# MoE expert loop: auxiliary work (scatter, placement, gather, gate spreading, final scale) split into a per-slot step schedule between the weight matmuls

A Trainium2 kernel in Tile, reviewed for correctness before it was run.

## The reference

~~~python
import jax, jax.numpy as jnp
from jax import lax
import numpy as np
D_MODEL = 2048
BATCH = 1
SEQ = 256
DEPTH = 1
CHUNK = 64
HEAD_DIM = 64
D_MIX = D_MODEL
N_HEADS_A = (D_MIX // 2) // HEAD_DIM
N_KV_A = N_HEADS_A // 4
WINDOW = 128
N_PREV_A = WINDOW // CHUNK
N_HEADS_B = (D_MIX // 2) // HEAD_DIM
N_PREV_B = 8
REL_CLIP = 128
N_REL = 2 * REL_CLIP + 1
DA_Q = N_HEADS_A * HEAD_DIM
DA_KV = N_KV_A * HEAD_DIM
DB = N_HEADS_B * HEAD_DIM
D_IN = DA_Q + 2 * DA_KV + 3 * DB
N_GROUPS = 4
EXPERTS_PER_GROUP = 8
N_EXPERTS = N_GROUPS * EXPERTS_PER_GROUP
TOP_K_INNER = 2
D_EXPERT = D_MODEL // 4
EPS = 1e-6
NEG_INF = -1e30
kernel_name = "hybrid_chunk_swa_relbias_hiermoe"
def rms_norm(x, g):
    xf = x.astype(jnp.float32)
    y = xf * lax.rsqrt(jnp.mean(xf * xf, axis=-1, keepdims=True) + EPS)
    return (y * g.astype(jnp.float32)).astype(x.dtype)
def modulate(h, shift, scale):
    return h * (1 + scale[:, None, :]) + shift[:, None, :]
def alibi_slopes(n_heads):
    return jnp.exp2(-8.0 * jnp.arange(1, n_heads + 1, dtype=jnp.float32) / n_heads)
def chunk_band_attention(q, k, v, n_prev, bias_fn, sinks):
    b, s, hq, dh = q.shape
    hkv = k.shape[2]
    rep = hq // hkv
    n_chunks = s // CHUNK
    band = (n_prev + 1) * CHUNK
    pad = n_prev * CHUNK
    kp = jnp.pad(k, ((0, 0), (pad, 0), (0, 0), (0, 0)))
    vp = jnp.pad(v, ((0, 0), (pad, 0), (0, 0), (0, 0)))
    qc = q.reshape(b, n_chunks, CHUNK, hkv, rep, dh).transpose(1, 0, 2, 3, 4, 5)
    scale = dh ** -0.5
    def one_chunk(args):
        q_i, ci = args
        kb = lax.dynamic_slice_in_dim(kp, ci * CHUNK, band, axis=1)
        vb = lax.dynamic_slice_in_dim(vp, ci * CHUNK, band, axis=1)
        logits = jnp.einsum('bqgrd,bkgd->bgrqk', q_i, kb).astype(jnp.float32) * scale
        q_pos = ci * CHUNK + jnp.arange(CHUNK)
        k_pos = (ci - n_prev) * CHUNK + jnp.arange(band)
        rel = q_pos[:, None] - k_pos[None, :]
        logits = logits + bias_fn(rel).reshape(hkv, rep, CHUNK, band)[None]
        logits = jnp.where((k_pos >= 0)[None, None, None, None, :], logits, NEG_INF)
        m = jnp.max(logits, axis=-1, keepdims=True)
        if sinks is not None:
            sink = sinks.astype(jnp.float32).reshape(1, hkv, rep, 1, 1)
            m = jnp.maximum(m, sink)
        p = jnp.exp(logits - m)
        denom = jnp.sum(p, axis=-1, keepdims=True)
        if sinks is not None:
            denom = denom + jnp.exp(sink - m)
        probs = (p / denom).astype(v.dtype)
        return jnp.einsum('bgrqk,bkgd->bqgrd', probs, vb)
    out = lax.map(one_chunk, (qc, jnp.arange(n_chunks)))
    return out.transpose(1, 0, 2, 3, 4, 5).reshape(b, s, hq * dh)
def hier_moe(h, w_rg, b_rg, w_re, b_re, w_gate, w_up, w_down):
    t = h.reshape(-1, D_MODEL)
    n_tok = t.shape[0]
    g_logits = (t @ w_rg + b_rg).astype(jnp.float32)
    g_prob = jax.nn.softmax(g_logits, axis=-1)
    g_idx = jnp.argmax(g_logits, axis=-1)
    p_g = jnp.take_along_axis(g_prob, g_idx[:, None], axis=-1)
    e_logits = (t @ w_re + b_re).astype(jnp.float32).reshape(n_tok, N_GROUPS, EXPERTS_PER_GROUP)
    sel = jnp.take_along_axis(e_logits, g_idx[:, None, None], axis=1)[:, 0]
    top_v, top_i = lax.top_k(sel, TOP_K_INNER)
    w_sel = jax.nn.softmax(top_v, axis=-1) * p_g
    ids = g_idx[:, None] * EXPERTS_PER_GROUP + top_i
    combine = jnp.sum(jax.nn.one_hot(ids, N_EXPERTS, dtype=jnp.float32) * w_sel[..., None], axis=1)
    y = jnp.zeros((n_tok, D_MODEL), jnp.float32)
    for e in range(N_EXPERTS):
        a = jax.nn.silu(t @ w_gate[e]) * (t @ w_up[e])
        y = y + combine[:, e:e + 1] * (a @ w_down[e]).astype(jnp.float32)
    return y.astype(h.dtype).reshape(h.shape)
def setup_inputs(seed: int = 0) -> dict:
    key = jax.random.key(seed)
    ks = jax.random.split(key, 24)
    f32 = jnp.float32
    L = DEPTH
    def nrm(k, shape, s):
        return jax.random.normal(k, shape, f32) * s
    return {
        "x": nrm(ks[0], (BATCH, SEQ, D_MODEL), 1.0),
        "c": nrm(ks[1], (BATCH, D_MODEL), 1.0),
        "w_ada": nrm(ks[2], (L, D_MODEL, 6 * D_MODEL), 0.5 * D_MODEL ** -0.5),
        "b_ada": nrm(ks[3], (L, 6 * D_MODEL), 0.02),
        "g_mix": 1.0 + nrm(ks[4], (L, D_MODEL), 0.02),
        "w_in": nrm(ks[5], (L, D_MODEL, D_IN), D_MODEL ** -0.5),
        "sinks_a": nrm(ks[6], (L, N_HEADS_A), 0.5),
        "rel_bias_b": nrm(ks[7], (L, N_HEADS_B, N_REL), 0.2),
        "g_out_a": 1.0 + nrm(ks[8], (L, DA_Q), 0.02),
        "g_out_b": 1.0 + nrm(ks[9], (L, DB), 0.02),
        "w_out": nrm(ks[10], (L, D_MIX, D_MODEL), D_MIX ** -0.5),
        "g_ffn": 1.0 + nrm(ks[11], (L, D_MODEL), 0.02),
        "w_router_group": nrm(ks[12], (L, D_MODEL, N_GROUPS), D_MODEL ** -0.5),
        "b_router_group": nrm(ks[13], (L, N_GROUPS), 0.01),
        "w_router_expert": nrm(ks[14], (L, D_MODEL, N_EXPERTS), D_MODEL ** -0.5),
        "b_router_expert": nrm(ks[15], (L, N_EXPERTS), 0.01),
        "w_gate": nrm(ks[16], (L, N_EXPERTS, D_MODEL, D_EXPERT), D_MODEL ** -0.5),
        "w_up": nrm(ks[17], (L, N_EXPERTS, D_MODEL, D_EXPERT), D_MODEL ** -0.5),
        "w_down": nrm(ks[18], (L, N_EXPERTS, D_EXPERT, D_MODEL), D_EXPERT ** -0.5),
        "w_ada_final": nrm(ks[19], (D_MODEL, 2 * D_MODEL), 0.5 * D_MODEL ** -0.5),
        "b_ada_final": nrm(ks[20], (2 * D_MODEL,), 0.02),
        "g_final": 1.0 + nrm(ks[21], (D_MODEL,), 0.02),
    }
def reference(x, c, w_ada, b_ada, g_mix, w_in, sinks_a, rel_bias_b, g_out_a, g_out_b, w_out,
              g_ffn, w_router_group, b_router_group, w_router_expert, b_router_expert,
              w_gate, w_up, w_down, w_ada_final, b_ada_final, g_final):
    b, s, _ = x.shape
    c_act = jax.nn.silu(c)
    slopes = alibi_slopes(N_HEADS_A)
    for l in range(DEPTH):
        mod = c_act @ w_ada[l] + b_ada[l]
        sh1, sc1, gt1, sh2, sc2, gt2 = jnp.split(mod, 6, axis=-1)
        h = modulate(rms_norm(x, g_mix[l]), sh1, sc1)
        proj = h @ w_in[l]
        qa, ka, va, qb, kb, vb = jnp.split(
            proj, np.cumsum([DA_Q, DA_KV, DA_KV, DB, DB]).tolist(), axis=-1)
        qa = qa.reshape(b, s, N_HEADS_A, HEAD_DIM)
        ka = ka.reshape(b, s, N_KV_A, HEAD_DIM)
        va = va.reshape(b, s, N_KV_A, HEAD_DIM)
        qb = qb.reshape(b, s, N_HEADS_B, HEAD_DIM)
        kb = kb.reshape(b, s, N_HEADS_B, HEAD_DIM)
        vb = vb.reshape(b, s, N_HEADS_B, HEAD_DIM)
        def alibi_bias(rel):
            return -slopes[:, None, None] * jnp.abs(rel).astype(jnp.float32)[None]
        rb = rel_bias_b[l]
        def rel_bias(rel):
            idx = jnp.clip(rel, -REL_CLIP, REL_CLIP) + REL_CLIP
            return rb[:, idx].astype(jnp.float32)
        o_a = chunk_band_attention(qa, ka, va, N_PREV_A, alibi_bias, sinks_a[l])
        o_b = chunk_band_attention(qb, kb, vb, N_PREV_B, rel_bias, None)
        o = jnp.concatenate([rms_norm(o_a, g_out_a[l]), rms_norm(o_b, g_out_b[l])], axis=-1)
        x = x + gt1[:, None, :] * (o @ w_out[l])
        h = modulate(rms_norm(x, g_ffn[l]), sh2, sc2)
        y = hier_moe(h, w_router_group[l], b_router_group[l], w_router_expert[l],
                     b_router_expert[l], w_gate[l], w_up[l], w_down[l])
        x = x + gt2[:, None, :] * y
    modf = c_act @ w_ada_final + b_ada_final
    shf, scf = jnp.split(modf, 2, axis=-1)
    return modulate(rms_norm(x, g_final), shf, scf)
_drawn_inputs = setup_inputs
def setup_inputs(seed=0):
    import zlib
    import numpy as np
    out = dict(_drawn_inputs(seed))
    spreads = {}
    factors = {'g_mix': 7.524,
     'sinks_a': 4.817,
     'rel_bias_b': 2.797,
     'g_out_a': 8.0,
     'g_out_b': 7.481,
     'g_ffn': 5.402,
     'b_router_group': 8.0,
     'b_router_expert': 8.0,
     'g_final': 8.025,
     'b_ada_final': 2.848}
    for name, (base, spread) in spreads.items():
        noise = np.random.default_rng([zlib.crc32(name.encode()), seed]).standard_normal(out[name].shape)
        drawn = base * np.exp(spread * noise) if base else spread * noise
        out[name] = __import__('jax').numpy.asarray(drawn.astype(out[name].dtype))
    for name, factor in factors.items():
        out[name] = (out[name] * factor).astype(out[name].dtype)
    return out
~~~

## The kernel before

This version passed the check below.

Parts that the change does not touch are left out, as marked.

~~~python
import math
from contextlib import ExitStack
import concourse.bass as bass
import concourse.tile as tile
from concourse import mybir
from concourse._compat import with_exitstack
from concourse.masks import make_identity
F32 = mybir.dt.float32
I32 = mybir.dt.int32
AF = mybir.ActivationFunctionType
ALU = mybir.AluOpType
AX = mybir.AxisListType
PSUM = bass.MemoryType.PSUM
D = 2048
SEQ = 256
EPS = 1e-6
NA = 16
NB = 16
HD = 64
D_IN = 4608
NG, EPG, NE = 4, 8, 32
FE = 512
REL = 257
UW = 384
SLOTS = 32
NEG = -1e30
RING = 6
VECTOR_TILES = [3, 0, 2, 2, 2, 2, 2, 2, 2, 2, 2, 4, 2, 3, 3, 2, 2, 2, 1, 2, 2, 0]
ROW_ADA, ROW_FIN, ROW_MIX, ROW_FFN, ROW_GFIN, ROW_OA, ROW_OB = 0, 24, 32, 36, 40, 44, 46
class Ring:
# ... lines 31 to 37 left out
    def pump(self):
        while len(self.tiles) < len(self.items):
# ... lines 40 to 43 left out
            t = self.pool.tile([128, 4096], F32, tag="ring", name=f"ring{i}")[:, 0 : math.prod(shape)]
# ... lines 45 to 61 left out
def block_kernel(ctx: ExitStack, tc: tile.TileContext, a: dict):
    nc = tc.nc
    V, S, G, PE = nc.vector, nc.scalar, nc.gpsimd, nc.tensor
    ctx.enter_context(tc.manual_schedule())
    const = ctx.enter_context(tc.tile_pool(name="const", bufs=1))
    ringp = ctx.enter_context(tc.tile_pool(name="ringp", bufs=RING))
    keep = ctx.enter_context(tc.tile_pool(name="keep", bufs=1))
    small = ctx.enter_context(tc.tile_pool(name="small", bufs=2))
    ring = Ring(nc, ringp, RING)
    ada, fin = a["w_ada"], a["w_ada_final"]
    w_in, w_out = a["w_in"], a["w_out"]
    def rows(w, row, n, col, width):
        return w[row : row + 128 * n, col : col + width].rearrange("(k p) n -> p k n", p=128)
    first_quarters = []
# ... lines 76 to 115 left out
    big = keep.tile([128, 2, D], F32, name="big")
# ... lines 117 to 119 left out
    x1 = keep.tile([128, 2, D], F32, name="x1")
    S.dma_start(out=x1, in_=a["x"].rearrange("(t p) n -> p t n", p=128))
    pr = const.tile([128, 512], F32, name="pr")
# ... lines 123 to 128 left out
    sinks = const.tile([128, NA], F32, name="sinks")
    S.dma_start(out=sinks, in_=a["sinks_a"].broadcast_to([128, NA]))
    wr = const.tile([128, 16, 36], F32, name="wr")
    br = const.tile([1, 36], F32, name="br")
    S.dma_start(out=br[:, 0:4], in_=a["b_router_group"])
    S.dma_start(out=br[:, 4:36], in_=a["b_router_expert"])
    U = a["scratch"]
    ident = const.tile([128, 128], F32, name="ident")
    make_identity(nc, ident)
    ones = const.tile([128, 128], F32, name="ones")
    G.memset(ones, 1.0)
    tri = const.tile([128, 128], F32, name="tri")
    G.iota(tri, pattern=[[1, 128]], base=0, channel_multiplier=-1, allow_small_or_imprecise_dtypes=True)
    V.tensor_scalar(tri, tri, 0.0, None, op0=ALU.is_gt)
    absm = const.tile([128, 256], F32, name="absm")
# ... lines 144 to 147 left out
    slot = const.tile([128, 128], F32, name="slot")
    G.iota(slot, pattern=[[1, 128]], base=-1000, channel_multiplier=0, allow_small_or_imprecise_dtypes=True)
    first = const.tile([128, 8], F32, name="first")
    G.iota(first, pattern=[[1, 8]], base=-100, channel_multiplier=0, allow_small_or_imprecise_dtypes=True)
    def pick(r, m):
        return ident[:, r : r + 1].to_broadcast([128, m])
    def rsqrt_mean(src, scale, n, name):
        v = small.tile([128, n], F32, tag=f"rv{n}", name=f"rv_{name}")
        V.tensor_scalar(v, src, scale, EPS, op0=ALU.mult, op1=ALU.add)
        l = small.tile([128, n], F32, tag=f"rl{n}", name=f"rl_{name}")
        S.activation(l, v, AF.Sqrt)
        r = keep.tile([128, n], F32, name=f"r_{name}")
# ... lines 160 to 165 left out
    posk = keep.tile([128, 2, NE], F32, name="posk")
    comb = keep.tile([128, 2, NE], F32, name="comb")
    gsc2 = keep.tile([128, 16], F32, name="gsc2")
    sh2c = keep.tile([128, 16], F32, name="sh2c")
    R = {n: keep.tile([128, 512], F32, name=f"R_{n}") for n in ("gt2", "scf", "shf")}
    cact = keep.tile([128, 16], F32, name="cact")
    rounds = keep.tile([1, NE], I32, name="rounds")
    busy = keep.tile([1, 8], I32, name="busy")
    most = keep.tile([1, 1], I32, name="most")
    with ExitStack() as sa:
        pa = sa.enter_context(tc.tile_pool(name="pa", bufs=1))
        pa2 = sa.enter_context(tc.tile_pool(name="pa2", bufs=2))
        ps = sa.enter_context(tc.tile_pool(name="ps", bufs=2, space=PSUM))
        def bank(tag, name, bufs=2):
            return ps.tile([128, 512], F32, tag=tag, name=name, bufs=bufs)
        oT = pa.tile([128, 16, SEQ], F32, name="oT")
# ... lines 182 to 192 left out
        ce = pa.tile([128, 16], F32, name="ce")
# ... lines 194 to 201 left out
        for q in range(4):
            PE.transpose(p1[:, q * 128 : (q + 1) * 128], pr[:, q:512:4], ident)
        def columns(psum, row, n):
            return psum.rearrange("p (q r) -> p r q", q=4)[:, row : row + n, :]
        gmix = pa.tile([128, 4, 4], F32, name="gmix")
        V.tensor_copy(gmix, columns(p0, ROW_MIX, 4))
        gout = pa.tile([128, 4, 4], F32, name="gout")
        V.tensor_copy(gout, columns(p0, ROW_OA, 4))
        gffn = pa.tile([128, 4, 4], F32, name="gffn")
        V.tensor_copy(gffn, columns(p1, ROW_FFN, 4))
        bsh2 = pa.tile([128, 4, 4], F32, name="bsh2")
        V.tensor_copy(bsh2, columns(p1, ROW_ADA + 12, 4))
        bsc2 = pa.tile([128, 4, 4], F32, name="bsc2")
        V.tensor_scalar(bsc2, columns(p1, ROW_ADA + 16, 4), 1.0, None, op0=ALU.add)
        goutc = gout.rearrange("p r q -> p (r q)")
        ss = pa.tile([128, 2], F32, name="ss")
# ... lines 218 to 220 left out
        hT = pa.tile([128, 16, SEQ], F32, name="hT")
# ... lines 222 to 231 left out
        for q, (gemv, part) in enumerate(first_quarters):
# ... lines 233 to 253 left out
            for s in range(2):
# ... lines 255 to 259 left out
                col = small.tile([128, 4], F32, tag=f"mod{s}", name=f"mod{q}{s}")
# ... lines 261 to 270 left out
            for c in range(4):
                kk = 4 * q + c
                for n in range(6):
                    out = (early["qA1"] + early["kvA"])[n // 2][:, (n % 2) * 256 : (n % 2 + 1) * 256]
                    PE.matmul(
                        out, lhsT=w[:, c, n * 128 : (n + 1) * 128], rhs=hT[:, kk, :], start=kk == 0 and n % 2 == 0, stop=kk == 15,
                        skip_group_check=True,
                    )
                for t in range(2):
                    PE.matmul(
                        early["kvA"][1][:, t * 256 : (t + 1) * 256], lhsT=hT[:, kk, t * 128 : (t + 1) * 128], rhs=w[:, c, 768:1024],
                        start=kk == 0 and t == 0, stop=kk == 15, skip_group_check=True,
                    )
            ring.release(part)
        S.copy(kA.rearrange("p c n -> p (c n)"), early["kvA"][0])
        S.dma_start(out=kS[0:64], in_=kA[64:128])
        S.dma_start(out=kS[64:128], in_=kA[0:64])
# ... lines 288 to 293 left out
        crt = pa.tile([128, 36], F32, name="crt")
        def vec_step(name, k, n, idx):
            w = ring.get(idx)
            width = 4096 // n
            if k == 0:
                accs[name] = pa.tile([128, 1024], F32, tag="acc", name=f"acc_{name[0]}{name[1]}")[:, 0:width]
                V.tensor_scalar(accs[name], w[:, 0, :], cact[:, 0:1], None, op0=ALU.mult)
            acc = accs[name]
            for kk in range(n):
                if k or kk:
                    c = n * k + kk
                    V.scalar_tensor_tensor(acc, w[:, kk, :], cact[:, c : c + 1], acc, op0=ALU.mult, op1=ALU.add)
            ring.release(idx)
            if n * (k + 1) == 16:
                later.append([1, lambda: vec_finish(name)])
        def vec_finish(name):
            acc = accs.pop(name)
# ... lines 311 to 313 left out
            for J in range(n):
                q = 32 * (lead + J)
                PE.matmul(pm[q : q + 32, :], lhsT=ones[:, 0:32], rhs=acc[:, J * 512 : (J + 1) * 512], start=True, stop=name != "gt1")
                if name == "gt1":
                    PE.matmul(pm[q : q + 32, :], lhsT=pick(ROW_ADA + 8 + lead + J, 32), rhs=pr, start=False, stop=True)
            part = slice(32 * lead, 32 * (lead + n))
            r = R[{"sh2": "scf", "sc2": "shf"}.get(name, name)]
            S.copy(r[part, :], pm[part, :])
            if name in ("sh2", "sc2") and lead:
                later.append([1, lambda: perm_columns(name, r)])
        def perm_columns(name, r):
            pm = bank("m", f"pp_{name}", 1)
# ... lines 326 to 328 left out
            if name == "sh2":
                V.tensor_tensor(sh2c.rearrange("p (r q) -> p r q", q=4), cols, bsh2, op=ALU.add)
                later.append([1, router_row])
            else:
                g = gsc2.rearrange("p (r q) -> p r q", q=4)
                V.tensor_tensor(g, cols, bsc2, op=ALU.add)
                V.tensor_tensor(g, g, gffn, op=ALU.mult)
        def spread(r, dst):
            for J in range(4):
                pm = bank("m", "pm_bc", 1)
                PE.matmul(pm, lhsT=pick(32 * J, 128), rhs=r, start=True, stop=True)
                S.copy(dst[:, J * 512 : (J + 1) * 512], pm)
        def router_row():
            pm = bank("m", "pm_rr", 1)
            PE.matmul(pm[:, 0:36], lhsT=ones[0:1, 0:128], rhs=br, start=True, stop=False)
            for k in range(16):
                PE.matmul(pm[:, 0:36], lhsT=sh2c[:, k : k + 1].to_broadcast([128, 128]), rhs=wr[:, k, :], start=False, stop=k == 15)
            V.tensor_copy(crt, pm[:, 0:36])
        half = {
            "qB0": oT[:, 8:12, :], "kB1": oT[:, 12:16, :],
            "kB0": bflat[:, 1536:2560].rearrange("p (c n) -> p c n", c=4), "vB0": bflat[:, 2560:3584].rearrange("p (t n) -> p t n", t=2),
            "qB1": pa.tile([128, 4, SEQ], F32, name="qB1"), "vB1": pa.tile([128, 2, 512], F32, name="vB1"),
        }
        sq = {"A": pa.tile([128, SEQ], F32, name="sqA"), "B": pa.tile([128, SEQ], F32, name="sqB")}
# ... lines 353 to 355 left out
        def bias_B(pair):
            bt = pa2.tile([128, 2, 256], F32, tag="biasB", name=f"biasB{pair}", bufs=4)
# ... lines 358 to 361 left out
        def scores(kind, h):
            if kind == "A":
                b, kv = 64 * (h % 2), h // 4
                q, k = qA[b : b + 64, h // 2, :], (kA if kv % 2 == h % 2 else kS)[b : b + 64, kv // 2, :]
                bias = pa2.tile([128, 256], F32, tag="biasA", name=f"biasA{h}")
                G.tensor_scalar(bias, absm, -(2.0 ** (-8.0 * (h + 1) / NA)), None, op0=ALU.mult)
            else:
                i = h % 8
                b = 64 * (i % 2)
# ... lines 371 to 376 left out
            st = pa2.tile([128, 384], F32, tag="st", name=f"st{kind}{h}")
            m = small.tile([128, 2], F32, tag="mx", name=f"mx{kind}{h}")
            low = -3e38
            V.tensor_tensor_reduce(st[:, 0:128], sp[:, 0:128], bias[:, 128:256], 1.0, low, ALU.add, ALU.max, m[:, 0:1])
            V.tensor_tensor_reduce(st[:, 128:384], sp[:, 128:384], bias, 1.0, low, ALU.add, ALU.max, m[:, 1:2])
            if kind == "B" and h % 2 and h // 2 < 4:
                bias_B(h // 2 + 4)
            if kind == "A":
                V.tensor_scalar(m, m, sinks[:, h : h + 1], -1.0, op0=ALU.max, op1=ALU.mult)
            else:
                V.tensor_scalar(m, m, -1.0, None, op0=ALU.mult)
            yield
            den = small.tile([128, 2], F32, tag="den", name=f"den{kind}{h}")
            S.activation(st[:, 0:128], st[:, 0:128], AF.Exp, bias=m[:, 0:1], accum_out=den[:, 0:1])
            S.activation(st[:, 128:384], st[:, 128:384], AF.Exp, bias=m[:, 1:2], accum_out=den[:, 1:2])
            if kind == "A":
                es = small.tile([128, 2], F32, tag="es", name=f"es{h}")
# ... lines 394 to 401 left out
        def turn(kind, h):
# ... lines 403 to 406 left out
            pt = pa2.tile([128, 384], F32, tag="pt", name=f"pt{kind}{h}")
            S.copy(pt, tp[:, 0:384])
            live["T", kind, h] = pt
        def values(kind, h):
            pt = live.pop(("T", kind, h))
            c = h // 2
            b = 64 * (h % 2)
# ... lines 414 to 416 left out
            if kind == "A":
                v, col = vA, (h // 4) * 64
            else:
                v, col = half[f"vB{h // 8}"], (h % 8) * 64
            PE.matmul(op[b : b + 64, 0:256], lhsT=v[:, 0, col : col + 64], rhs=pt[:, 0:256], start=True, stop=False, skip_group_check=True)
            PE.matmul(op[b : b + 64, 128:256], lhsT=v[:, 1, col : col + 64], rhs=pt[:, 256:384], start=False, stop=True, skip_group_check=True)
            if h % 2:
                cc = c + (8 if kind == "B" else 0)
                S.activation(oT[:, cc, :], op[:, 0:256], AF.Identity, scale=goutc[:, cc : cc + 1])
                s = sq[kind]
                if c == (4 if kind == "A" else 0):
                    S.activation(s, op[:, 0:256], AF.Square)
                else:
                    s2 = pa2.tile([128, SEQ], F32, tag="sq", name=f"sq{kind}{c}", bufs=1)
                    S.activation(s2, op[:, 0:256], AF.Square)
                    G.tensor_tensor(s, s, s2, op=ALU.add)
                if h == (7 if kind == "A" else 15):
                    later.append([1, lambda: norm_o(kind)])
        def norm_o(kind):
            pm = bank("m", f"pn{kind}", 1)
            for t in range(2):
                PE.matmul(pm[:, t : t + 1], lhsT=sq[kind][:, t * 128 : (t + 1) * 128], rhs=ones[:, 0:1], start=True, stop=True)
            rO[kind] = rsqrt_mean(pm[:, 0:2], 1.0 / 1024, 2, f"o{kind}")
        ready, line, later = [], [], []
        def weave(n=1):
# ... lines 442 to 446 left out
            if not n:
                return
            batch, ready[:] = ready[:n], ready[n:]
            line.insert(0, batch)
            for depth, step in ((2, values), (1, turn)):
                if len(line) > depth:
                    for item in line[depth]:
                        step(*item)
            heads = [scores(*item) for item in batch]
            while heads:
# ... lines 457 to 460 left out
        def in_step(name, h, idx):
# ... lines 462 to 465 left out
            for s in range(2):
                for k in range(8):
                    kk = 8 * h + k
                    if name[0] == "v":
                        PE.matmul(b[s], lhsT=hT[:, kk, s * 128 : (s + 1) * 128], rhs=w[:, k, :], start=kk == 0, stop=kk == 15)
                    else:
                        for n in range(2):
                            c = 2 * s + n
                            PE.matmul(
                                b[s][:, n * 256 : (n + 1) * 256], lhsT=w[:, k, c * 128 : (c + 1) * 128], rhs=hT[:, kk, :],
                                start=kk == 0 and n == 0, stop=kk == 15, skip_group_check=True,
                            )
                if s == 1:
                    ring.release(idx)
                if h == 1:
                    if name[0] == "v":
                        S.copy(half[name][:, s, :], b[s])
                    else:
                        dst, scale = dest[name]
                        S.activation(dst[:, 2 * s : 2 * s + 2, :].rearrange("p c n -> p (c n)"), b[s], AF.Identity, scale=scale)
                weave(2 * s)
                yield
        ss2 = pa.tile([128, 2, 4], F32, name="ss2")
        def out_step(i, idx):
            w = ring.get(idx)
            kind, n = ("A", "B")[i // 4], i % 4
            sl = slice(n * 512, (n + 1) * 512)
            if i == 0:
                spread(R["gt1"], gt1bc)
            if i == 4:
                while ready or any(line) or later:
                    weave(2)
            for t in range(2):
# ... lines 499 to 501 left out
                if t == 1:
                    ring.release(idx)
                dst = hflat[:, D + t * 512 : D + (t + 1) * 512]
                V.scalar_tensor_tensor(dst, b, rO[kind][:, t : t + 1], gt1bc[:, sl], op0=ALU.mult, op1=ALU.mult)
                (G if kind == "A" else V).tensor_tensor(x1[:, t, sl], x1[:, t, sl], dst, op=ALU.add)
                if kind == "B":
                    G.tensor_copy(
                        big[:, t, sl].rearrange("q (j p) -> q j p", j=4), x1[:, t, sl].rearrange("q (p j) -> q j p", j=4)
                    )
                    S.activation(dst, x1[:, t, sl], AF.Square, accum_out=ss2[:, t, n : n + 1])
                if kind == "B" and n:
                    (router_products if t else router_turns)(n - 1)
                weave(2)
                yield
        lg = {}
        def router_turns(n):
            for c in range(2):
# ... lines 519 to 524 left out
                for j in range(2):
                    kk = 4 * n + 2 * c + j
                    if j:
                        S.activation(hh[:, j, :], tp[:, j * 256 : (j + 1) * 256], AF.Identity, scale=gsc2[:, kk : kk + 1])
                    else:
                        V.tensor_scalar(hh[:, j, :], tp[:, j * 256 : (j + 1) * 256], gsc2[:, kk : kk + 1], None, op0=ALU.mult)
        def router_products(n):
            if n == 0:
                lg["p"] = bank("v", "lg", 1)
            for c in range(2):
                hh = hflat[:, D + 1024 + c * 512 : D + 1024 + (c + 1) * 512].rearrange("p (j n) -> p j n", j=2)
                for j in range(2):
                    kk = 4 * n + 2 * c + j
                    for t in range(2):
                        PE.matmul(
                            lg["p"][:, t * 64 : t * 64 + 36], lhsT=hh[:, j, t * 128 : (t + 1) * 128], rhs=wr[:, kk, :],
                            start=kk == 0 and t == 0, stop=kk == 15, skip_group_check=True,
                        )
        for pair in range(4):
# ... lines 544 to 546 left out
        for name, h, idx, extra in order:
            step = out_step(h, idx) if name == "wo" else in_step(name, h, idx)
            for n, _ in enumerate(step):
                queue += (extra[:1], extra[1:])[n]
                while queue and not (queue[0][1] == 0 and accs):
                    vec_step(*queue.pop(0))
            if h == 1:
# ... lines 554 to 557 left out
                elif name == "kB1":
                    ready += [("B", h) for h in range(8, 16)]
        while later or queue:
            weave(0)
            while queue and not (queue[0][1] == 0 and accs):
                vec_step(*queue.pop(0))
        router_turns(3)
        router_products(3)
        def tmp(shape, name):
            return keep.tile(shape, F32, name=name)
# ... lines 568 to 571 left out
        L = tmp([128, 2, 36], "L")
# ... lines 573 to 575 left out
        def over(x, n):
            return x.unsqueeze(2).to_broadcast([128, 2, n])
        def one_hot_max(v, n, name):
            m, mask, low = tmp([128, 2], f"{name}m"), tmp([128, 2, n], f"{name}h"), tmp([128, 2], f"{name}l")
# ... lines 580 to 584 left out
            V.tensor_tensor(mask, fb, over(low, n), op=ALU.is_equal)
            return m, mask
        mg, hg = one_hot_max(gl, 4, "g")
        eg = tmp([128, 2, 4], "eg")
# ... lines 589 to 604 left out
        PE.matmul(pp[:, 0:32], lhsT=tri, rhs=sel[:, 0, :], start=True, stop=True)
        PE.matmul(pp[:, 32:64], lhsT=ones, rhs=sel[:, 0, :], start=True, stop=False)
        PE.matmul(pp[:, 32:64], lhsT=tri, rhs=sel[:, 1, :], start=False, stop=True)
        for t in range(2):
            PE.matmul(pp[0:32, 64:96], lhsT=ones[:, 0:32], rhs=sel[:, t, :], start=t == 0, stop=t == 1)
        V.scalar_tensor_tensor(posk.rearrange("p t e -> p (t e)"), sel.rearrange("p t e -> p (t e)"), -1000.0, pp[:, 0:64], op0=ALU.mult, op1=ALU.add)
        cnt = tmp([1, 32], "cnt")
        V.tensor_copy(cnt, pp[0:1, 64:96])
    pb1 = ctx.enter_context(tc.tile_pool(name="pb1", bufs=1))
    pb = ctx.enter_context(tc.tile_pool(name="pb", bufs=2))
    psb = ctx.enter_context(tc.tile_pool(name="psb", bufs=1, space=PSUM))
    def mbank(tag, name, bufs):
        return psb.tile([128, 512], F32, tag=tag, name=name, bufs=bufs)
    def spread(r, row, dst, n=4):
        for J in range(n):
            pm = mbank("m", "bc", 2)
            PE.matmul(pm, lhsT=pick(32 * J, 128), rhs=r, start=True, stop=False)
            PE.matmul(pm, lhsT=pick(row + J, 128), rhs=pr, start=False, stop=True)
            S.copy(dst[:, J * 512 : (J + 1) * 512], pm)
    def place(pk, name):
        pt = pb.tile([128, 2, 4, SLOTS], F32, tag="place", name=f"pl_{name}")
        V.tensor_tensor(
            pt, pk.unsqueeze(3).to_broadcast([128, 2, 4, SLOTS]), slot[:, 0:SLOTS].unsqueeze(1).unsqueeze(1).to_broadcast([128, 2, 4, SLOTS]), op=ALU.is_equal
        )
        pn = pb1.tile([128, 2, 128], F32, tag="placen", name=f"pn_{name}")
        for t in range(2):
            V.tensor_scalar(pn[:, t, :], pt[:, t].rearrange("p e c -> p (e c)"), r2[:, t : t + 1], None, op0=ALU.mult)
        return pt, pn
    def gather_part(xg, pn, q, name):
        pm = mbank("m", f"g{q}_{name}", 2)
        for i in range(4):
            kk = 4 * q + i
            for t in range(2):
                PE.matmul(
                    pm[:, i * 128 : (i + 1) * 128], lhsT=big[:, t, kk * 128 : (kk + 1) * 128], rhs=pn[:, t, :],
                    start=t == 0 and i == 0, stop=t == 1, skip_group_check=True,
                )
        for i in range(4):
            kk = 4 * q + i
            if i % 2:
                S.activation(xg[:, kk, :], pm[:, i * 128 : (i + 1) * 128], AF.Identity, bias=sh2c[:, kk : kk + 1], scale=gsc2[:, kk : kk + 1])
            else:
                V.tensor_scalar(
                    xg[:, kk, :], pm[:, i * 128 : (i + 1) * 128], gsc2[:, kk : kk + 1], sh2c[:, kk : kk + 1], op0=ALU.mult, op1=ALU.add
                )
    def gather(pn, name):
        xg = pb.tile([128, 16, 128], F32, tag="xg", name=f"xg_{name}")
        for q in range(4):
            gather_part(xg, pn, q, name)
        return xg
    def scatter_matrix(pt, cb, name):
        pw = pb1.tile([128, 2, 4, SLOTS], F32, tag="placew", name=f"pw_{name}")
        V.tensor_tensor(pw, pt, cb.unsqueeze(3).to_broadcast([128, 2, 4, SLOTS]), op=ALU.mult)
        return turned(pw.rearrange("p t e c -> p t (e c)"), name)
    def turned(pw, name):
        pm = mbank("m", f"sm_{name}", 2)
        for t in range(2):
            PE.transpose(pm[:, t * 128 : (t + 1) * 128], pw[:, t, :], ident)
        sm = pb.tile([128, SEQ], F32, tag="smat", name=f"smat_{name}")
        S.copy(sm, pm[:, 0:SEQ])
        return sm
    def gate_up(bankt, xg, w, J):
        for j in range(4):
            kk = 4 * J + j
            for e in range(4):
                PE.matmul(
                    bankt[32 * e : 32 * e + 32, :], lhsT=xg[:, kk, 32 * e : 32 * e + 32], rhs=w[e // 2][:, e % 2, j, :],
                    start=kk == 0, stop=kk == 15, skip_group_check=True,
                )
    def activate(gp, up, name):
        act = pb1.tile([128, 512], F32, tag="act", name=f"act_{name}")
        S.activation(act, gp, AF.Exp, scale=-1.0)
        V.tensor_scalar(act, act, 1.0, None, op0=ALU.add)
        V.reciprocal(act, act)
        V.tensor_tensor(act, act, gp, op=ALU.mult)
        V.tensor_tensor(act, act, up, op=ALU.mult)
        pm = mbank("m", f"at_{name}", 2)
        aT = pb1.tile([128, 4, 128], F32, tag="actT", name=f"actT_{name}")
        for c in range(4):
            PE.transpose(pm[:, c * 128 : (c + 1) * 128], act[:, c * 128 : (c + 1) * 128], ident)
        S.copy(aT.rearrange("p c n -> p (c n)"), pm)
        return aT
    def down(yp, aT, w, fc):
        for n, y in enumerate(yp):
            for e in range(4):
                PE.matmul(
                    y[32 * e : 32 * e + 32, :], lhsT=aT[:, fc, 32 * e : 32 * e + 32], rhs=w(e)[:, n * 512 : (n + 1) * 512],
                    start=fc == 0, stop=fc == 3, skip_group_check=True,
                )
    def gated(yp, ch, name):
        ys = pb.tile([128, 2, 512], F32, tag="ys", name=f"ys_{name}{ch}")
        for n in range(2):
            c = ch * 1024 + n * 512
            V.tensor_tensor(ys[:, n, :], yp[n], gt2bc[:, c : c + 512], op=ALU.mult)
        return ys
    def scatter(sm, ys, ch, name, last=False):
        for n in range(2):
            for t in range(2):
                pm = mbank("m", f"sc_{name}{ch}{n}{t}", 2)
                PE.matmul(pm, lhsT=sm[:, t * 128 : (t + 1) * 128], rhs=ys[:, n, :], start=True, stop=True)
                c = slice(ch * 1024 + n * 512, ch * 1024 + (n + 1) * 512)
                V.tensor_tensor(x1[:, t, c], x1[:, t, c], pm, op=ALU.add)
                if last:
                    S.activation(rl, x1[:, t, c], AF.Square, accum_out=ss3[:, t, 2 * ch + n : 2 * ch + n + 1])
                    G.tensor_tensor(big[:, t, c], x1[:, t, c], gscf[:, c], op=ALU.mult)
    gt2bc = pb1.tile([128, D], F32, name="gt2bc")
    ss3 = pb1.tile([128, 2, 4], F32, name="ss3")
    pt, pn = place(posk[:, :, 0:4], "g0")
    more = tmp([1, NE], "more")
    V.tensor_scalar(more, cnt, SLOTS + 128.0, None, op0=ALU.is_gt)
# ... lines 715 to 731 left out
    V.tensor_tensor(h1, h1, h2, op=ALU.add)
    V.tensor_tensor(comb.rearrange("p t (g e) -> p t g e", g=4), hg8, h1.unsqueeze(2).to_broadcast([128, 2, 4, 8]), op=ALU.mult)
    def further_rounds():
        with tc.If(nc.values_load(most[0:1, 0:1], min_val=0, max_val=2) > 0):
            pke = pb1.tile([128, 2], F32, name="pke")
            cbe = pb1.tile([128, 2], F32, name="cbe")
            with tc.For_i(0, 8, 1) as g, tc.If(nc.values_load(busy[0:1, bass.ds(g, 1)], min_val=0, max_val=2) > 0), tc.For_i(g * 4, g * 4 + 4, 1) as e:
                V.tensor_copy(pke, posk[:, :, bass.ds(e, 1)].rearrange("p t o -> p (t o)"))
                V.tensor_copy(cbe, comb[:, :, bass.ds(e, 1)].rearrange("p t o -> p (t o)"))
                V.tensor_scalar(pke, pke, 128.0 - SLOTS, None, op0=ALU.add)
                n_e = nc.values_load(rounds[0:1, bass.ds(e, 1)], min_val=0, max_val=2)
                with tc.For_i(0, n_e, 1) as _:
                    V.tensor_scalar(pke, pke, -128.0, None, op0=ALU.add)
                    pnf = pb1.tile([128, 2, 128], F32, tag="placen", name="pn_f")
                    pwf = pb1.tile([128, 2, 128], F32, tag="placew", name="pw_f")
                    for t in range(2):
                        V.tensor_scalar(pnf[:, t, :], slot, pke[:, t : t + 1], r2[:, t : t + 1], op0=ALU.is_equal, op1=ALU.mult)
                        V.tensor_scalar(pwf[:, t, :], slot, pke[:, t : t + 1], cbe[:, t : t + 1], op0=ALU.is_equal, op1=ALU.mult)
                    xgf = gather(pnf, "f")
                    smf = turned(pwf, "f")
                    gf, uf = mbank("g", "gf", 1), mbank("u", "uf", 1)
                    for J in range(4):
                        for w, pbk in (("w_gate", gf), ("w_up", uf)):
                            part = pb.tile([128, 4, 512], F32, tag="spare", name="spare")
                            src = a[w][bass.ds(e, 1), J * 512 : (J + 1) * 512, :].rearrange("o (p j) f -> p o (j f)", j=4)
                            nc.sync.dma_start(out=part.rearrange("p (o j) f -> p o (j f)", o=1), in_=src)
                            for k in range(4):
                                PE.matmul(
                                    pbk, lhsT=xgf[:, 4 * J + k, :], rhs=part[:, k, :],
                                    start=J == 0 and k == 0, stop=J == 3 and k == 3,
                                )
                    aTf = activate(gf, uf, "f")
                    for ch in range(2):
                        ypf = [mbank("y", f"yf{ch}{n}", 4) for n in range(2)]
                        for c2 in range(2):
                            part = pb.tile([128, 2, 1024], F32, tag="spare", name="spare")
                            src = a["w_down"][bass.ds(e, 1), c2 * 256 : (c2 + 1) * 256, ch * 1024 : (ch + 1) * 1024]
                            nc.sync.dma_start(out=part, in_=src.rearrange("o (c p) n -> p (o c) n", p=128))
                            for c in range(2):
                                for n in range(2):
                                    PE.matmul(
                                        ypf[n], lhsT=aTf[:, 2 * c2 + c, :], rhs=part[:, c, n * 512 : (n + 1) * 512],
                                        start=c2 == 0 and c == 0, stop=c2 == 1 and c == 1,
                                    )
                        scatter(smf, gated(ypf, ch, "f"), ch, "f")
    pending = []
    four = pb1.tile([128, 2], F32, name="four")
    V.tensor_reduce(four[:, 0:1], ident[:, 0:128:32], axis=AX.X, op=ALU.add)
    xg = pb.tile([128, 16, 128], F32, tag="xg", name="xg_g0")
    gather_part(xg, pn, 0, "g0")
    for g in range(8):
        gu, dn = moe_tiles[g]
        gp, up = mbank("g", f"gp{g}", 1), mbank("u", f"up{g}", 1)
        for J in range(4):
            if g == 0 and J < 3:
                gather_part(xg, pn, J + 1, "g0")
            for i, pbk in ((0, gp), (1, up)):
                pair = gu[2 * J + i]
                gate_up(pbk, xg, [ring.get(idx) for idx in pair], J)
                for idx in pair:
                    ring.release(idx)
            if J == 0:
                for job in pending:
                    scatter(*job)
                pending = []
            if g == 7 and J >= 1 and J < 3:
                if J == 1:
                    gscf = pb.tile([128, 16, 128], F32, tag="xg", name="gscf").rearrange("p k n -> p (k n)")
                for b in (2 * J - 2, 2 * J - 1):
                    c = slice(b * 512, (b + 1) * 512)
                    pm = mbank("m", f"gf{b}", 2)
                    PE.matmul(pm, lhsT=pick(ROW_GFIN + b, 128), rhs=pr, start=True, stop=True)
                    S.copy(gscf[:, c], pm)
                    pm = mbank("m", f"sf{b}", 2)
                    PE.matmul(pm, lhsT=pick(32 * b, 128), rhs=R["scf"], start=True, stop=False)
                    PE.matmul(pm, lhsT=pick(ROW_FIN + 4 + b, 128), rhs=pr, start=False, stop=True)
                    V.scalar_tensor_tensor(gscf[:, c], pm, 1.0, gscf[:, c], op0=ALU.add, op1=ALU.mult)
        if g == 0:
            spread(R["gt2"], ROW_ADA + 20, gt2bc)
            sm = scatter_matrix(pt, comb[:, :, 0:4], "g0")
        if g < 7:
            pt, pn = place(posk[:, :, 4 * g + 4 : 4 * g + 8], f"g{g + 1}")
            xg = gather(pn, f"g{g + 1}")
        aT = activate(gp, up, f"g{g}")
        if g == 7:
            S.activation(four[:, 1:2], four[:, 0:1], AF.Sqrt)
            rl = pb1.tile([128, 512], F32, tag="act", name="rl")
        if g < 7:
            yp = [mbank("y", f"yp{g}{n}", 4) for n in range(4)]
            for fc in range(4):
                pair = [ring.get(idx) for idx in dn[fc]]
                down(yp, aT, lambda e: pair[e // 2][:, e % 2, :], fc)
                for idx in dn[fc]:
                    ring.release(idx)
            pending = [(sm, gated(yp[2 * ch : 2 * ch + 2], ch, f"g{g}"), ch, f"g{g}") for ch in range(2)]
        else:
            for ch in range(2):
                yp = [mbank("y", f"yp{g}{ch}{n}", 4) for n in range(2)]
                for fc in range(4):
                    w = ring.get(dn[ch * 4 + fc])
                    down(yp, aT, lambda e: w[:, e, :], fc)
                    ring.release(dn[ch * 4 + fc])
                    if fc == 1 and ch == 1:
                        for job in pending:
                            scatter(*job)
                        pending = []
                    if fc == 1 and ch == 0:
                        shbc = pb.tile([128, 16, 128], F32, tag="xg", name="shbc").rearrange("p k n -> p (k n)")
                        spread(R["shf"], ROW_FIN, shbc, 2)
                pending.append((sm, gated(yp, ch, f"g{g}"), ch, f"g{g}", True))
        if g < 7:
            sm = scatter_matrix(pt, comb[:, :, 4 * g + 4 : 4 * g + 8], f"g{g + 1}")
        if g == 0:
            for job in pending:
                scatter(*job)
            pending = []
            further_rounds()
    tails = [mbank("u", "tail0", 1), mbank("g", "tail1", 1)]
    for n in range(2):
        PE.matmul(tails[n], lhsT=pick(ROW_FIN + 2 + n, 128), rhs=pr, start=True, stop=False)
    for job in pending:
        scatter(*job)
    sst3 = pb1.tile([128, 2], F32, name="sst3")
    V.tensor_reduce(sst3, ss3, axis=AX.X, op=ALU.add)
    r3 = rsqrt_mean(sst3, 1.0 / D, 2, "n3")
    out = a["out"].rearrange("(t p) n -> p t n", p=128)
    for t in range(2):
        for n in range(2):
            c = slice(n * 512, (n + 1) * 512)
            V.scalar_tensor_tensor(big[:, t, c], big[:, t, c], r3[:, t : t + 1], shbc[:, c], op0=ALU.mult, op1=ALU.add)
        nc.sync.dma_start(out=out[:, t, 0:1024], in_=big[:, t, 0:1024])
    for b, cuts in enumerate(last_blocks):
        part = mbank("y", f"part{b}", 4)
        quarters = 16 if b == 0 else 14
        for c0, c1, idx in cuts:
            w = ring.get(idx)
            for c in range(c0, c1):
                if c < quarters:
# ... lines 870 to 873 left out
                    )
                else:
                    PE.matmul(tails[b], lhsT=cact[:, c : c + 1].to_broadcast([128, 128]), rhs=w[:, c - c0, :], start=False, stop=False)
            ring.release(idx)
            if c1 == quarters:
                sums = pb.tile([128, 2, 512], F32, tag="ys", name=f"sums{b}")[:, 0, :]
                S.copy(sums, part)
        PE.matmul(tails[b], lhsT=four[:, 0:1].to_broadcast([128, 128]), rhs=sums, start=False, stop=True)
        c = slice(1024 + b * 512, 1536 + b * 512)
        for t in range(2):
            V.scalar_tensor_tensor(big[:, t, c], big[:, t, c], r3[:, t : t + 1], tails[b], op0=ALU.mult, op1=ALU.add)
            nc.sync.dma_start(out=out[:, t, c], in_=big[:, t, c])
def kernel(**inputs):
# ... lines 887 to 896 left out
    host["rel_bias_b"] = host["rel_bias_b"].reshape(NB, REL)
    nc = bacc.Bacc("TRN2", target_bir_lowering=False, num_devices=1)
    a = {}
    for n, v in host.items():
        a[n] = nc.dram_tensor(n, v.shape, mybir.dt.from_np(v.dtype), kind="ExternalInput").ap()
    a["scratch"] = nc.dram_tensor("scratch", (NB, UW), F32, kind="Internal").ap()
    a["out"] = nc.dram_tensor("out", (SEQ, D), F32, kind="ExternalOutput").ap()
    with tile.TileContext(nc) as tc:
        block_kernel(tc, a)
    r = run_bass_kernel_spmd(nc, [host], core_ids=[0])
    return r.results[0]["out"].reshape(1, SEQ, D)
~~~

## The change

The loop over the eight expert groups used to issue its auxiliary work in large blocks. The new version cuts that work into small closures and hangs them on twelve numbered slots, so TensorE alternates weight matmuls with one short job at a time. The jobs are the previous group's scatter, the next group's placement and gather, the spreading of `gt2`, and the final-norm scale. `activate` is split so that the SiLU part runs while the last `up` matmuls are still streaming, and `scatter_matrix` moves to the start of its own group.

~~~diff
--- before.py
+++ after.py
@@ -614,10 +614,10 @@
     pb = ctx.enter_context(tc.tile_pool(name="pb", bufs=2))
     psb = ctx.enter_context(tc.tile_pool(name="psb", bufs=1, space=PSUM))
     def mbank(tag, name, bufs):
         return psb.tile([128, 512], F32, tag=tag, name=name, bufs=bufs)
-    def spread(r, row, dst, n=4):
-        for J in range(n):
+    def spread(r, row, dst, js=range(4)):
+        for J in js:
             pm = mbank("m", "bc", 2)
             PE.matmul(pm, lhsT=pick(32 * J, 128), rhs=r, start=True, stop=False)
             PE.matmul(pm, lhsT=pick(row + J, 128), rhs=pr, start=False, stop=True)
             S.copy(dst[:, J * 512 : (J + 1) * 512], pm)
@@ -647,12 +647,14 @@
                 V.tensor_scalar(
                     xg[:, kk, :], pm[:, i * 128 : (i + 1) * 128], gsc2[:, kk : kk + 1], sh2c[:, kk : kk + 1], op0=ALU.mult, op1=ALU.add
                 )
     def gather(pn, name):
-        xg = pb.tile([128, 16, 128], F32, tag="xg", name=f"xg_{name}")
+        xg = new_xg(name)
         for q in range(4):
             gather_part(xg, pn, q, name)
         return xg
+    def new_xg(name):
+        return pb.tile([128, 16, 128], F32, tag="xg", name=f"xg_{name}")
     def scatter_matrix(pt, cb, name):
         pw = pb1.tile([128, 2, 4, SLOTS], F32, tag="placew", name=f"pw_{name}")
         V.tensor_tensor(pw, pt, cb.unsqueeze(3).to_broadcast([128, 2, 4, SLOTS]), op=ALU.mult)
         return turned(pw.rearrange("p t e c -> p t (e c)"), name)
@@ -671,13 +673,17 @@
                     bankt[32 * e : 32 * e + 32, :], lhsT=xg[:, kk, 32 * e : 32 * e + 32], rhs=w[e // 2][:, e % 2, j, :],
                     start=kk == 0, stop=kk == 15, skip_group_check=True,
                 )
     def activate(gp, up, name):
+        return combined(silu(gp, name), up, name)
+    def silu(gp, name):
         act = pb1.tile([128, 512], F32, tag="act", name=f"act_{name}")
         S.activation(act, gp, AF.Exp, scale=-1.0)
         V.tensor_scalar(act, act, 1.0, None, op0=ALU.add)
         V.reciprocal(act, act)
         V.tensor_tensor(act, act, gp, op=ALU.mult)
+        return act
+    def combined(act, up, name):
         V.tensor_tensor(act, act, up, op=ALU.mult)
         pm = mbank("m", f"at_{name}", 2)
         aT = pb1.tile([128, 4, 128], F32, tag="actT", name=f"actT_{name}")
         for c in range(4):
@@ -696,10 +702,10 @@
         for n in range(2):
             c = ch * 1024 + n * 512
             V.tensor_tensor(ys[:, n, :], yp[n], gt2bc[:, c : c + 512], op=ALU.mult)
         return ys
-    def scatter(sm, ys, ch, name, last=False):
-        for n in range(2):
+    def scatter(sm, ys, ch, name, last=False, ns=(0, 1)):
+        for n in ns:
             for t in range(2):
                 pm = mbank("m", f"sc_{name}{ch}{n}{t}", 2)
                 PE.matmul(pm, lhsT=sm[:, t * 128 : (t + 1) * 128], rhs=ys[:, n, :], start=True, stop=True)
                 c = slice(ch * 1024 + n * 512, ch * 1024 + (n + 1) * 512)
@@ -776,56 +782,75 @@
                         scatter(smf, gated(ypf, ch, "f"), ch, "f")
     pending = []
     four = pb1.tile([128, 2], F32, name="four")
     V.tensor_reduce(four[:, 0:1], ident[:, 0:128:32], axis=AX.X, op=ALU.add)
-    xg = pb.tile([128, 16, 128], F32, tag="xg", name="xg_g0")
+    xg = new_xg("g0")
     gather_part(xg, pn, 0, "g0")
+    def final_scale(b):
+        c = slice(b * 512, (b + 1) * 512)
+        pm = mbank("m", f"gf{b}", 2)
+        PE.matmul(pm, lhsT=pick(ROW_GFIN + b, 128), rhs=pr, start=True, stop=True)
+        S.copy(gscf[:, c], pm)
+        pm = mbank("m", f"sf{b}", 2)
+        PE.matmul(pm, lhsT=pick(32 * b, 128), rhs=R["scf"], start=True, stop=False)
+        PE.matmul(pm, lhsT=pick(ROW_FIN + 4 + b, 128), rhs=pr, start=False, stop=True)
+        V.scalar_tensor_tensor(gscf[:, c], pm, 1.0, gscf[:, c], op0=ALU.add, op1=ALU.mult)
+    after = {}
     for g in range(8):
         gu, dn = moe_tiles[g]
         gp, up = mbank("g", f"gp{g}", 1), mbank("u", f"up{g}", 1)
+        steps = [[] for _ in range(12)]
+        if g:
+            for k, job in enumerate(pending):
+                for n in range(2):
+                    steps[2 * k + n].append(lambda job=job, n=n: scatter(*job, ns=(n,)))
+            pending = []
+        else:
+            for J in range(4):
+                steps[(3, 4, 5, 6)[J]].append(lambda J=J: spread(R["gt2"], ROW_ADA + 20, gt2bc, (J,)))
+        if g < 7:
+            def next_place(g=g):
+                after["place"] = place(posk[:, :, 4 * g + 4 : 4 * g + 8], f"g{g + 1}")
+                after["xg"] = new_xg(f"g{g + 1}")
+            def next_gather(q, g=g):
+                gather_part(after["xg"], after["place"][1], q, f"g{g + 1}")
+            steps[3 if g else 6].append(next_place)
+            for q in range(4):
+                steps[(4, 5, 6, 7)[q] if g else (7, 8, 9, 10)[q]].append(lambda q=q: next_gather(q))
+        else:
+            gscf = new_xg("gscf").rearrange("p k n -> p (k n)")
+            for b in range(4):
+                steps[4 + b].append(lambda b=b: final_scale(b))
+        sm = scatter_matrix(pt, comb[:, :, 4 * g : 4 * g + 4], f"g{g}")
         for J in range(4):
             if g == 0 and J < 3:
                 gather_part(xg, pn, J + 1, "g0")
             for i, pbk in ((0, gp), (1, up)):
                 pair = gu[2 * J + i]
                 gate_up(pbk, xg, [ring.get(idx) for idx in pair], J)
                 for idx in pair:
                     ring.release(idx)
-            if J == 0:
-                for job in pending:
-                    scatter(*job)
-                pending = []
-            if g == 7 and J >= 1 and J < 3:
-                if J == 1:
-                    gscf = pb.tile([128, 16, 128], F32, tag="xg", name="gscf").rearrange("p k n -> p (k n)")
-                for b in (2 * J - 2, 2 * J - 1):
-                    c = slice(b * 512, (b + 1) * 512)
-                    pm = mbank("m", f"gf{b}", 2)
-                    PE.matmul(pm, lhsT=pick(ROW_GFIN + b, 128), rhs=pr, start=True, stop=True)
-                    S.copy(gscf[:, c], pm)
-                    pm = mbank("m", f"sf{b}", 2)
-                    PE.matmul(pm, lhsT=pick(32 * b, 128), rhs=R["scf"], start=True, stop=False)
-                    PE.matmul(pm, lhsT=pick(ROW_FIN + 4 + b, 128), rhs=pr, start=False, stop=True)
-                    V.scalar_tensor_tensor(gscf[:, c], pm, 1.0, gscf[:, c], op0=ALU.add, op1=ALU.mult)
-        if g == 0:
-            spread(R["gt2"], ROW_ADA + 20, gt2bc)
-            sm = scatter_matrix(pt, comb[:, :, 0:4], "g0")
-        if g < 7:
-            pt, pn = place(posk[:, :, 4 * g + 4 : 4 * g + 8], f"g{g + 1}")
-            xg = gather(pn, f"g{g + 1}")
-        aT = activate(gp, up, f"g{g}")
-        if g == 7:
-            S.activation(four[:, 1:2], four[:, 0:1], AF.Sqrt)
-            rl = pb1.tile([128, 512], F32, tag="act", name="rl")
+                if J == 3 and i == 0:
+                    act = silu(gp, f"g{g}")
+                if J < 3 or i == 0:
+                    for step in steps[2 * J + i]:
+                        step()
+        aT = combined(act, up, f"g{g}")
         if g < 7:
             yp = [mbank("y", f"yp{g}{n}", 4) for n in range(4)]
             for fc in range(4):
                 pair = [ring.get(idx) for idx in dn[fc]]
                 down(yp, aT, lambda e: pair[e // 2][:, e % 2, :], fc)
                 for idx in dn[fc]:
                     ring.release(idx)
+                for step in steps[7 + fc]:
+                    step()
             pending = [(sm, gated(yp[2 * ch : 2 * ch + 2], ch, f"g{g}"), ch, f"g{g}") for ch in range(2)]
+            pt, pn = after["place"]
+            xg = after["xg"]
         else:
+            S.activation(four[:, 1:2], four[:, 0:1], AF.Sqrt)
+            rl = pb1.tile([128, 512], F32, tag="act", name="rl")
             for ch in range(2):
                 yp = [mbank("y", f"yp{g}{ch}{n}", 4) for n in range(2)]
                 for fc in range(4):
                     w = ring.get(dn[ch * 4 + fc])
@@ -835,13 +860,11 @@
                         for job in pending:
                             scatter(*job)
                         pending = []
                     if fc == 1 and ch == 0:
-                        shbc = pb.tile([128, 16, 128], F32, tag="xg", name="shbc").rearrange("p k n -> p (k n)")
-                        spread(R["shf"], ROW_FIN, shbc, 2)
+                        shbc = new_xg("shbc").rearrange("p k n -> p (k n)")
+                        spread(R["shf"], ROW_FIN, shbc, range(2))
                 pending.append((sm, gated(yp, ch, f"g{g}"), ch, f"g{g}", True))
-        if g < 7:
-            sm = scatter_matrix(pt, comb[:, :, 4 * g + 4 : 4 * g + 8], f"g{g + 1}")
         if g == 0:
             for job in pending:
                 scatter(*job)
             pending = []
~~~

## The check

The check is the build for the chip, then a run in the instruction-level simulator with its race detector on. The run must end, and the outputs must be finite and agree with the reference within bounds. The ways it can end:

A. it passes
B. a data race: two accesses to the same memory (SBUF, PSUM or DRAM) that nothing orders, a PSUM bank conflict among them
C. a semaphore race: a wait that different increments can meet, or an increment or clear that is not ordered with a wait and can change what the wait sees
D. deadlock or hang: instructions wait on each other for ever, whether the build finds the cycle, the simulator stops, or the run times out
E. NaN or inf turns up in an output or on the way
F. wrong values: finite, but they differ from the reference by more than the check allows
G. a read of memory that was never written or still holds another tile's data, or an access out of bounds
H. the build refuses the kernel: no space, an operand or instruction that the hardware rules do not allow, or a check of the builder such as low-precision accumulation
I. the chip stops the program with an error

## The review, before the run

**Step table: which slots are drained.** This is the riskiest part, because work now runs only if some loop visits its index.
- The gate/up loop runs `steps[2 * J + i]` under `if J < 3 or i == 0`. That covers slots 0 to 6 and skips 7.
- Slots 7 to 10 are drained only by `for step in steps[7 + fc]`, which sits inside `if g < 7`.

Filled slots per trip:
- g = 0: `spread` in 3, 4, 5, 6; `next_place` in 6; gathers in 7, 8, 9, 10. All are drained.
- g = 1 to 6: scatters in 0 to 3 (none for g = 1, whose `pending` is empty); `next_place` in 3; gathers in 4, 5, 6, 7. All are drained, slot 7 at fc = 0.
- g = 7: scatters in 0 to 3; `steps[4 + b].append(lambda b=b: final_scale(b))` fills 4, 5, 6, 7. The `else` branch has its own `ch`/`fc` loop and never touches `steps`, so slot 7 is not drained and `final_scale(3)` is never emitted.

**Consequence.** `final_scale(b)` is the only writer of `gscf[:, b*512:(b+1)*512]`. Columns 1536:2048 of `gscf` therefore have no writer.

They do have a reader. The ch = 1 job appended with `last=True` runs in the tail. With n = 1 it executes `G.tensor_tensor(big[:, t, c], x1[:, t, c], gscf[:, c], op=ALU.mult)` with c = 1536:2048, for both t.

`gscf` is a tile of tag `xg`, which has two slots. `xg_g7` is live when `gscf` is first written, so `gscf` takes the slot of `xg_g6`. `xg_g6` had filled all 16 × 128 columns. The unwritten quarter still belongs to that earlier tile (its kk = 12 to 15), and the simulator refuses such a read. If it did not, the values would be finite and the last 512 output columns wrong. The old code did blocks 0 and 1 at J = 1 and blocks 2 and 3 at J = 2, so all four were written.

**Could anything fail earlier?**
- `placen` (one slot): `pn_g0` is last read by the gather at J = 2, before slot 6 places `pn_g1`. Later ones are gathered before the next `place`. `pn_g1` is consumed in slots 7 to 10, before `further_rounds` takes `placen`. Safe.
- `place` (two slots): `pt_g1` stays live through `further_rounds`, which uses no `place` tile. Safe.
- `placew` (one slot): each `pw` is transposed inside `scatter_matrix`. Safe.
- `smat` (two slots): at the start of g, `smat_{g-1}` is pending and `smat_{g-2}` has been scattered. Safe.
- `xg` (two slots): current and next only; `xg_f` and `shbc` each find a slot whose reads precede them. `shbc` has two quarters written and only those two read.
- `ys` (two slots): the previous pair is consumed in slots 0 to 3, before the next `gated`.
- `act`, `actT`: `silu` reads `gp` after its J = 3 matmuls. `rl` takes `act` after the transposes in `combined`.
- PSUM: 2 + 1 + 1 + 4 = 8 banks, unchanged. Every `m` tile is evacuated right after it is filled, so no slot cycle appears.
- Ring gets and releases keep their order, so the weight stream is unchanged.
- `gt2bc`: its four blocks are written in slots 3 to 6 of g = 0, before the first `gated`.
- Closures bind `job`, `n`, `J`, `q`, `g` and `b` as defaults. `gscf` is assigned before any `final_scale` call.
- Races: Tile derives the semaphores from the accesses, and the change adds none by hand.
- Numerics: same operations and dtypes. The scatter order into `x1` is preserved.

**Least trusted place:** `steps[4 + b].append(lambda b=b: final_scale(b))` at b = 3, together with the g = 7 branch that drains no slot from 7 on.

Chances: A 3%, B 1%, C 1%, D 2%, E 3%, F 6%, G 82%, H 1%, I 1%.

Forecast: G.

## The result

The version read memory that it had not written, or went out of bounds.

~~~text
RuntimeError: Attempt to read data for sbuf tensor xg_gscf_5598 (id: 627) accessed memory that's potentially conflicting with
  - xg_g6_5006 (line 656, id: 573)
~~~

## The repair

A later version passed the same check. Against the failing version:

~~~diff
--- before.py
+++ after.py
@@ -813,19 +813,19 @@
                 after["xg"] = new_xg(f"g{g + 1}")
             def next_gather(q, g=g):
                 gather_part(after["xg"], after["place"][1], q, f"g{g + 1}")
             steps[3 if g else 6].append(next_place)
             for q in range(4):
                 steps[(4, 5, 6, 7)[q] if g else (7, 8, 9, 10)[q]].append(lambda q=q: next_gather(q))
         else:
             gscf = new_xg("gscf").rearrange("p k n -> p (k n)")
             for b in range(4):
-                steps[4 + b].append(lambda b=b: final_scale(b))
+                steps[3 + b].append(lambda b=b: final_scale(b))
         sm = scatter_matrix(pt, comb[:, :, 4 * g : 4 * g + 4], f"g{g}")
         for J in range(4):
             if g == 0 and J < 3:
                 gather_part(xg, pn, J + 1, "g0")
             for i, pbk in ((0, gp), (1, up)):
                 pair = gu[2 * J + i]
                 gate_up(pbk, xg, [ring.get(idx) for idx in pair], J)
                 for idx in pair:
                     ring.release(idx)
~~~

## Why

**The fault.** The work list of trip g = 7 has an entry in a slot that nothing drains. The line `steps[4 + b].append(lambda b=b: final_scale(b))`, with b from 0 to 3, fills slots 4, 5, 6 and 7. Two places run slots.
- The gate/up loop runs `steps[2 * J + i]` under `if J < 3 or i == 0`. With J from 0 to 3 and i from 0 to 1 this gives 0 to 6; the pair J = 3, i = 1, which would be slot 7, is excluded.
- `for step in steps[7 + fc]` runs slots 7 to 10, but it stands inside `if g < 7`. The `else` branch has its own `ch`/`fc` loop and never reads `steps`.

So `final_scale(3)` is put in a list and never called. No error is raised in Python, because an unused closure is legal.

**From there to the message.** `final_scale(b)` holds the only writes to columns `b * 512` to `(b + 1) * 512` of `gscf`. With b = 3 missing, columns 1536 to 2047 are never written in that tile.

They are read. The ch = 1 job is appended with `last=True` and runs in the last `for job in pending` loop. At n = 1 its slice is `c` = 1024 + 512 to 2048, and it issues `G.tensor_tensor(big[:, t, c], x1[:, t, c], gscf[:, c], op=ALU.mult)`, for t = 0 and t = 1. The other columns were written in slots 4 to 6.

The tag `xg` sits in pool `pb`, which has two buffers. `gscf` is first written while the tile of group 7 is live, so it gets the buffer that group 6 used. Group 6 had filled all 16 × 128 columns of it. The missing quarter therefore still carries the bytes of `xg_g6`, and the tool names exactly that pair: a read of `xg_gscf_5598` in conflict with `xg_g6_5006`.

**The repair.** One line changes: `steps[4 + b]` becomes `steps[3 + b]`. The four blocks now land in slots 3, 4, 5 and 6, which are drained at J = 1 (i = 1), J = 2 (both values of i) and J = 3 (i = 0). All four writes are issued before any job with `last=True`. This cures the cause: the missing write is restored, where silencing the check would have left it missing.

Slot 3 also holds a scatter of the previous group (k = 1, n = 1). It was appended earlier and so runs first; both are run. The first write to `gscf` moves up by one slot, to J = 1, when group 6's gate/up matmuls have all been issued in the trip before.

The other lines of the repair's hunk are context. The splitting of `activate` into `silu` and `combined`, the `ns` argument of `scatter`, the `js` argument of `spread` and the move of `scatter_matrix` are unchanged by the repair, and the repaired version passed with them.

**What is not settled.** The message does not print the reading instruction or its column range. That it is the `G.tensor_tensor` at ch = 1, n = 1 follows from the code, since every other read of `gscf`, in `final_scale` or in the `last=True` scatters of columns 0 to 1535, comes after a write of the same columns. Which of t = 0 and t = 1 was refused is not shown. Draining slot 7 in the `else` branch would also restore the write (not run).

## On a chip

Yes: nothing in the code would stop the read, so output columns 1536 to 2047 of all 256 rows would be scaled by leftover gathered activations of group 6 instead of the final norm's scale, with finite wrong numbers and no error. This rests on the code; no run on a chip is shown.

## The review in hindsight

The forecast was right in letter and in cause. The step that decided it was listing, for each trip, which slots are filled and then which loop drains each one: "covers slots 0 to 6 and skips 7", set against a second drain that "sits inside `if g < 7`". Trips 0 to 6 also use slot 7, and the review found it drained in all of them (naming fc = 0 for trips 1 to 6), which isolates trip 7 as the only one that loses an entry.

It then followed the lost closure to a reader, the ch = 1 job at n = 1, and used the two buffers of tag `xg` to name the tile whose bytes would still be there. The tool printed that same pair. That second step is what separates G from F: the old bytes are finite, but the simulator refuses the read before any comparison with the reference.

No real flaw stands out in the places it called safe; the repaired version passed with those parts unchanged.

## What to carry to other kernels

When inline work is turned into closures on numbered slots, write down for every trip which indices are filled and which loops drain them, and look hardest at the first and last trips, where one drain loop may sit in a branch not taken. A closure that is never called raises nothing where it is lost; its effects are simply missing, here a write, so look for the readers of what it would have written. For a tile in a rotating tag, a partly written tile read in full can expose the previous tenant's bytes.
